# A change to a kernel

A Trainium2 kernel in raw Bass. Each change is traced through the code before it is run; then its result is given, and at the end why.

## The inputs

From the reference program:

~~~python
D_MODEL = 1024
BATCH = 1
SEQ = 256
DEPTH = 1
CHUNK = 64
D_MIX = D_MODEL
N_GROUPS = 4
GROUP_W = D_MIX // N_GROUPS
HEAD_DIM = 64
FOX_HEADS = GROUP_W // HEAD_DIM
FOX_DH = HEAD_DIM
Q_BLOCK = 128
FOX_BIAS_INIT = 2.0
GDN_HEADS = GROUP_W // HEAD_DIM
GDN_DK = HEAD_DIM
GDN_DV = HEAD_DIM
GDN_CONV = 4
HG_HEADS = GROUP_W // HEAD_DIM
HG_DK = HEAD_DIM
HG_DV = HEAD_DIM
HG_KW = HG_HEADS * HG_DK
GLA_HEADS = GROUP_W // HEAD_DIM
GLA_DV = HEAD_DIM
GLA_DK = HEAD_DIM // 2
GLA_KW = GLA_HEADS * GLA_DK
GLA_RANK = 16
GLA_NORM = 16.0
LA_BLOCK = 16
D_FF = ((8 * D_MODEL // 3 + 255) // 256) * 256
FFN_CONV = 3
EPS = 1e-6
IN_SIZES = (
    3 * GROUP_W, FOX_HEADS,
    3 * GROUP_W, GDN_HEADS, GDN_HEADS, GROUP_W,
    HG_KW, HG_KW, GROUP_W, GROUP_W,
    2 * GLA_KW, GROUP_W, GLA_RANK, GROUP_W,
)
IN_COLS = sum(IN_SIZES)
A_HEADS = 8
A_HEAD_DIM = 64
A_WIDTH = A_HEADS * A_HEAD_DIM
MOBA_BLOCK = 256
MOBA_TOPK = 3
MOBA_Q_CHUNK = 32
B_HEADS = 8
B_NOPE = 64
B_ROPE = 32
def setup_inputs(seed=0):
    out = dict(first_inputs(seed))
    for name, value in second_inputs(seed + 1).items():
        if name != "x":
            out[name + "_2"] = value
    return out
def setup_inputs(seed=0):
    import zlib
    import numpy as np
    out = dict(_drawn_inputs(seed))
    spreads = {}
    factors = {'fox_b_f': 19.006,
     'gla_b_gk': 4.737,
     'ffn_conv_b': 4.253,
     'mix_norm_g_2': 8.0,
     'q_norm_g_2': 8.0,
     'kv_norm_g_2': 8.0,
     'ffn_norm_g_2': 43.766,
     'final_norm_g_2': 7.497}
    for name, (base, spread) in spreads.items():
        noise = np.random.default_rng([zlib.crc32(name.encode()), seed]).standard_normal(out[name].shape)
        drawn = base * np.exp(spread * noise) if base else spread * noise
        out[name] = jnp.asarray(drawn.astype(out[name].dtype))
    for name, factor in factors.items():
        out[name] = (out[name] * factor).astype(out[name].dtype)
    return out
~~~

## The kernel

This version passes the check below. Parts that the changes do not touch are left out, as marked.

~~~python
import math
import numpy as np
import concourse.bass as bass
from concourse import mybir
F32 = mybir.dt.float32
F16 = mybir.dt.float16
I32 = mybir.dt.int32
U32 = mybir.dt.uint32
ALU = mybir.AluOpType
ACT = mybir.ActivationFunctionType
AX = mybir.AxisListType
DEBUG = ()
S = 256
D = 1024
DFF = 2816
EPS = 1e-6
BIG = 1e30
TWO_PI = 2.0 * math.pi
PI_A = 6.28125
PI_B = 0.00193500518798828125
PI_C = TWO_PI - PI_A - PI_B
ROUND = 12582912.0
SLOT = 2048
NSLOTS = 5
AHEAD = 10
FIRST = 8
W_UP = 64.0
X_UP = 16.0
G_UP = 1024.0
FIRST_COLS = [
# ... lines 31 to 37 left out
FIRST_AT = {}
# ... lines 39 to 43 left out
FIRST_GROUPS = [284, 512, 512, 512, 512, 512]
SECOND_GROUPS = [512] * 7 + [416]
NP2 = 4000
CONST_AT = {}
def constant_block():
    p = np.arange(128)[:, None]
    f = np.arange(128)[None, :]
    parts = []
    def put(name, a):
        CONST_AT[name] = (sum(x.shape[1] for x in parts), a.shape[1])
        parts.append(np.ascontiguousarray(a, dtype=np.float32))
# ... lines 55 to 57 left out
    put("iota", np.tile(np.arange(128.0), (128, 1)))
# ... lines 59 to 61 left out
    put("freq", np.tile(np.concatenate([freq_a, freq_b])[None, :], (128, 1)))
# ... lines 63 to 83 left out
CONSTS = constant_block()
NCONST = CONSTS.shape[1]
COLS = [("norm1", 8), ("norm2", 8), ("mix", 8), ("ffn", 8), ("qn", 2), ("kvn", 1), ("foxq", 1), ("foxk", 1),
        ("gconv", 24), ("fconv", 132), ("fbias", 44)]
COL_AT = {}
# ... lines 89 to 92 left out
NCOLS = _o
ROWS = [("foxo", 64), ("gdno", 64), ("hgo", 64), ("glao", 64), ("alog", 4), ("dtb", 4), ("foxb", 4), ("glab", 128)]
ROW_AT = {}
# ... lines 96 to 99 left out
NROWS = _o
def n_pieces(widths):
    return [(g, half, w) for g, w in enumerate(widths) for half in range(2)]
class Lane:
    def __init__(self, eng, sem):
        self.e = eng
        self.sem = sem
        self.n = 0
        self.past = {}
    def wait(self, *marks):
        for m in marks:
            if m is None:
                continue
            if type(m) is list:
                self.wait(*m)
                continue
            sem, value = m
            if self.past.get(id(sem), 0) < value:
                self.e.wait_ge(sem, value)
                self.past[id(sem)] = value
    def mark(self, ins):
        ins.then_inc(self.sem, 1)
        self.n += 1
        return (self.sem, self.n)
    def now(self):
        return (self.sem, self.n)
class Banks:
    def __init__(self, tensors, pe):
        self.free = [(t, None) for t in tensors]
        self.pe = pe
    def take(self):
        t, m = self.free.pop(0)
        self.pe.wait(m)
        return t
    def give(self, t, m):
        self.free.append((t, m))
class Ring:
    def __init__(self, lane, tensor, sems, loads):
        self.lane, self.tensor, self.sems, self.loads = lane, tensor, sems, loads
        self.issued = 0
        self.taken = 0
        self.freed = 0
        for _ in range(NSLOTS):
            self.issue(None)
    def issue(self, mark):
        if self.issued >= len(self.loads):
            return
        k = self.issued % NSLOTS
        src = self.loads[self.issued]
        self.lane.wait(mark)
        n = src.shape[1]
        self.lane.e.dma_start(self.tensor[:, k * SLOT:k * SLOT + n], src).then_inc(self.sems[k], 16)
        self.issued += 1
    def take(self):
        i = self.taken
        self.taken += 1
        k = i % NSLOTS
        n = self.loads[i].shape[1]
        return self.tensor[:, k * SLOT:k * SLOT + n], (self.sems[k], 16 * (i // NSLOTS + 1))
    def give(self, mark):
        self.freed += 1
        self.issue(mark)
class Splits:
    def __init__(self, ring, A, V, bufs, count):
        self.ring, self.A, self.V, self.bufs = ring, A, V, bufs
        self.count, self.filled, self.taken = count, 0, 0
        self.marks = []
        for _ in bufs:
            self.fill(None)
# ... lines 169 to 182 left out
    def take(self):
        self.taken += 1
        return self.marks[self.taken - 1]
    def give(self, mark):
        self.fill(mark)
class Arena:
    def __init__(self, tensor, size):
        self.t, self.size, self.at = tensor, size, 0
    def take(self, *shape):
        n = int(np.prod(shape))
        assert self.at + n <= self.size, (self.at, n, self.size)
        ap = self.t[:, self.at:self.at + n]
        self.at += n
        if len(shape) == 2:
            return ap.rearrange("p (a b) -> p a b", a=shape[0])
        if len(shape) == 3:
            return ap.rearrange("p (a b c) -> p a b c", a=shape[0], b=shape[1])
        return ap
    def reset(self):
        self.at = 0
def bc(ap, *shape):
    return ap.broadcast_to([ap.shape[0], *shape])
def program(nc, d, out, dbg):
    tensors = {}
    def sbuf(name, n, dt=F32):
        return nc.alloc_sbuf_tensor(name, [128, n], dt)
    V = Lane(nc.vector, nc.alloc_semaphore("vector_done"))
    A = Lane(nc.scalar, nc.alloc_semaphore("scalar_done"))
    P = Lane(nc.tensor, nc.alloc_semaphore("tensor_done"))
    G = Lane(nc.gpsimd, nc.alloc_semaphore("gpsimd_done"))
    Y = Lane(nc.sync, nc.alloc_semaphore("sync_done"))
    banks = Banks([nc.alloc_psum_tensor(f"bank{i}", [128, 512], F32) for i in range(8)], P)
# ... lines 215 to 217 left out
    X = sbuf("X", 2 * D)[:, :].rearrange("p (t n) -> p t n", t=2)
    HT = sbuf("HT", 2 * D)[:, :].rearrange("p (c n) -> p c n", c=8)
# ... lines 220 to 222 left out
    ARENA = 33920
    arena = Arena(sbuf("arena", ARENA), ARENA)
    def K(name):
        a, n = CONST_AT[name]
        return cst[:, a:a + n]
    def C(name, i=0, n=1):
        a, _ = COL_AT[name]
        return cols[:, a + i:a + i + n]
    def R(name):
        a, n = ROW_AT[name]
        return rows[:, a:a + n]
    ident = K("ident")
    ones = K("ones")
    s_in = nc.alloc_semaphore("inputs_landed")
    s_x = nc.alloc_semaphore("x_landed")
# ... lines 238 to 245 left out
    def list_loads(flat, sizes):
        at = 0
        for n in sizes:
            loads.append(flat[at:at + 128 * n].rearrange("(p n) -> p n", p=128))
            at += 128 * n
# ... lines 251 to 266 left out
    ring = Ring(Y, ring_t, [nc.alloc_semaphore(f"slot{i}_landed") for i in range(NSLOTS)], loads)
    for lane in (V, A, P, G):
        lane.wait(in_mark, x_mark)
    turn = [0]
    def copy_out(dst, src, after, scale=None):
        turn[0] += 1
        if turn[0] % 2:
            A.wait(after)
            if scale is None:
                return A.mark(nc.scalar.copy(dst, src))
            return A.mark(nc.scalar.activation(dst, src, ACT.Copy, scale=scale))
        V.wait(after)
        if scale is None:
            return V.mark(nc.vector.tensor_copy(dst, src))
        return V.mark(nc.vector.tensor_scalar(dst, src, scale, None, ALU.mult))
    def v(ins):
        return V.mark(ins)
    def a(ins):
        return A.mark(ins)
    nv, na, nt, ng = nc.vector, nc.scalar, nc.tensor, nc.gpsimd
    def power_mhalf(ap, after):
        n = ap.shape[-1]
        G.wait(after)
        return G.mark(ng.tensor_tensor(ap, ap, K("half")[:, 0:n], ALU.pow))
    def barrier():
        marks = [lane.now() for lane in (V, A, P, G)]
        for lane in (V, A, P, G):
            lane.wait(*marks)
        return marks
    def norm_to_T(src, src_mark, gain, dst):
# ... lines 297 to 330 left out
        return marks
    def split_buffers(n):
        return [tuple(arena.take(1024).bitcast(F16) for _ in range(2)) for _ in range(n)]
    def split_T(src, marks):
        chunks = src.shape[1]
        hi, lo = (arena.take(chunks * 128).bitcast(F16).rearrange("p (c n) -> p c n", c=chunks) for _ in range(2))
        done = []
        for t in range(2):
            for c0 in range(0, chunks, 4):
                at = (slice(None), slice(c0, c0 + 4), slice(t * 128, (t + 1) * 128))
                A.wait(marks)
                m = a(na.activation(hi[at], src[at], ACT.Copy, scale=X_UP))
                V.wait(m, marks)
                done.append(v(nv.scalar_tensor_tensor(out=lo[at], in0=src[at], scalar=X_UP, in1=hi[at],
                                                      op0=ALU.mult, op1=ALU.subtract)))
        return hi, lo, done
    UN = 1.0 / (W_UP * X_UP)
    def three(out_, stat, mov, start, stop):
        nt.matmul(out_, stat[0], mov[0], start=start, stop=False)
        nt.matmul(out_, stat[0], mov[1], start=False, stop=False)
        return nt.matmul(out_, stat[1], mov[0], start=False, stop=stop)
    def project_n(hT, h_marks, widths, sink, chunks=8, per=4, splits=None):
        for g, w in enumerate(widths):
            pieces = []
            for c0 in range(0, chunks, per):
                if splits:
                    h_, l_, m = splits.take()
                    pieces.append(([x_.rearrange("p (c n) -> p c n", n=w) for x_ in (h_, l_)], m))
                else:
                    ap, m = ring.take()
                    pieces.append((ap.rearrange("p (c n) -> p c n", n=w), m))
            for t in range(2):
                b = banks.take()
                P.wait(h_marks)
                ts_ = slice(t * 128, (t + 1) * 128)
                for c in range(chunks):
                    ap, m = pieces[c // per]
                    P.wait(m)
                    st, sp = c == 0, c == chunks - 1
                    if splits:
                        mm = three(b[:, 0:w], [x_[:, c, ts_] for x_ in hT], [x_[:, c % per, :] for x_ in ap], st, sp)
                    else:
                        mm = nt.matmul(b[:, 0:w], hT[:, c, ts_], ap[:, c % per, :], start=st, stop=sp)
                pm = P.mark(mm)
                if t == 1:
                    for _ in pieces:
                        (splits or ring).give(pm)
                sink(g, t, b, pm, UN if splits else None)
                yield
    def products_t(splits, n, hT, h_marks, sink):
        for i in range(n):
            h_, l_, m = splits.take()
            w = [x_.rearrange("p (c n) -> p c n", c=8) for x_ in (h_, l_)]
            b = banks.take()
            P.wait(m, h_marks)
            for k in range(2):
                for c in range(8):
                    mm = three(b[:, k * 256:(k + 1) * 256], [x_[:, c, k * 128:(k + 1) * 128] for x_ in w],
                               [x_[:, c, :] for x_ in hT], c == 0, c == 7)
            pm = P.mark(mm)
            splits.give(pm)
            sink(i, b, pm)
            yield
    def to_heads_T(srcs, after, dst, rows_n, scale=None):
        marks = []
        for k0 in range(0, len(srcs), 4):
            b = banks.take()
            P.wait(after)
            n = min(4, len(srcs) - k0)
            for k in range(n):
                tr = nt.transpose(b[0:rows_n, k * 128:(k + 1) * 128], srcs[k0 + k], ident)
            pm = P.mark(tr)
            cm = copy_out(dst[0:rows_n, k0:k0 + n, :],
                          b[0:rows_n, 0:n * 128].rearrange("p (k n) -> p k n", k=n), pm,
                          None if scale is None else scale[0:rows_n, :])
            banks.give(b, cm)
            marks.append(cm)
        return marks
    def head_rstd(src, n_heads, width, after, mean=True, scale=1.0, sq=None):
        if sq is None:
            sq = arena.take(2, n_heads * width)
# ... lines 412 to 424 left out
    def heads(ap, w=64):
        return ap.rearrange("p t (h w) -> p t h w", w=w)
    def over(sc, w=64):
        return sc.unsqueeze(3).broadcast_to([128, sc.shape[1], sc.shape[2], w])
    def out_norm(o, o_mark, gain, dst, gate=None, gate_mark=None):
# ... lines 430 to 434 left out
        last = dst if gate is None else o
# ... lines 436 to 442 left out
        return m
    def attention(n_heads, qT, kT, vN, scale, o, bias=None, ready=None):
        sums = tempo.take(2 * n_heads)
        mx = tempo.take(2 * n_heads)
# ... lines 447 to 452 left out
        for h in range(n_heads):
# ... lines 454 to 488 left out
            if h % 4 == 0:
                ob = banks.take()
            P.wait(cm)
            j = h % 4
            nt.matmul(ob[:, j * 64:(j + 1) * 64], pt[k][:, 0:128], vN(h, 0), start=True, stop=True)
# ... lines 494 to 511 left out
    marks_out = []
    def run(*gens):
        live = list(gens)
        while live:
            for g in list(live):
                try:
                    next(g)
                except StopIteration:
                    live.remove(g)
    def soft_terms(dst, x, after):
        V.wait(after)
        m = v(nv.scalar_tensor_tensor(out=dst, in0=x, scalar=-1.0, in1=x, op0=ALU.mult, op1=ALU.min))
        A.wait(m)
        m = a(na.activation(dst, dst, ACT.Exp))
        A.wait(m)
        return a(na.activation(dst, dst, ACT.Ln, bias=1.0))
    def log_sigmoid(dst, x, after):
        m = soft_terms(dst, x, after)
        V.wait(m)
        return v(nv.scalar_tensor_tensor(out=dst, in0=x, scalar=0.0, in1=dst, op0=ALU.min, op1=ALU.subtract))
    h_marks = norm_to_T(X, x_mark, "norm1", HT)
    arena.reset()
    barrier()
    P1 = arena.take(2, NP1)
    qkv = arena.take(2, 768)
    mixers_at = arena.at
    raw = arena.take(6, 259)
    conv = arena.take(6, 256)
    MIX = HT.rearrange("p c n -> p (c n)").rearrange("p (t n) -> p t n", t=2)
    p1_marks = [None] * 6
    def cols_of(name):
        at = FIRST_AT[name]
        return P1[:, :, at:at + dict(FIRST_COLS)[name]]
    V.wait()
    raw_zero = v(nv.memset(raw[:, :, 0:3], 0.0))
    state = {}
    def gdn_conv():
        cm = []
        def sink(piece, b, pm):
            A.wait(pm)
            m = a(na.activation(raw[:, 2 * piece:2 * piece + 2, 3:259], b[:, :].rearrange("p (k n) -> p k n", k=2),
                                ACT.Copy, scale=UN))
            banks.give(b, m)
            for k in range(2 * piece, 2 * piece + 2):
                V.wait(m, raw_zero)
                last = v(nv.tensor_scalar(conv[:, k, :], raw[:, k, 0:256], C("gconv", 4 * k), None, ALU.mult))
                for j in range(1, 4):
                    V.wait(last)
                    last = v(nv.scalar_tensor_tensor(out=conv[:, k, :], in0=raw[:, k, j:j + 256],
                                                     scalar=C("gconv", 4 * k + j), in1=conv[:, k, :],
                                                     op0=ALU.mult, op1=ALU.add))
                cm.append(last)
        yield from products_t(splits, 3, hs, hs_marks, sink)
        A.wait(cm[-1])
        sm = a(na.activation(conv, conv, ACT.Silu))
        for t in range(2):
            for k0 in (0, 4):
                n = min(4, 6 - k0)
                b = banks.take()
                P.wait(sm)
                for k in range(n):
                    tr = nt.transpose(b[:, k * 128:(k + 1) * 128], conv[:, k0 + k, t * 128:(t + 1) * 128], ident)
                pm = P.mark(tr)
                m = copy_out(qkv[:, t, k0 * 128:(k0 + n) * 128], b[:, 0:n * 128], pm)
                banks.give(b, m)
                state.setdefault("qkv", []).append(m)
                yield
    def first_projection(g0, h_, m_, groups, sp):
        def sink(g, t, b, pm, un):
            g += g0
            at = sum(FIRST_GROUPS[:g])
            w = FIRST_GROUPS[g]
            m = copy_out(P1[:, t, at:at + w], b[:, 0:w], pm, un)
            banks.give(b, m)
            p1_marks[g] = (p1_marks[g] or []) + [m]
        yield from project_n(h_, m_, groups, sink, splits=sp)
    h0, h1, hs_marks = split_T(HT, h_marks)
    hs = (h0, h1)
    splits = Splits(ring, A, V, split_buffers(4), 5)
    run(gdn_conv())
    run(first_projection(0, hs, hs_marks, FIRST_GROUPS[0:1], splits))
    first = first_projection(1, HT, h_marks, FIRST_GROUPS[1:], None)
    def gdn():
        q, k, vv = qkv[:, :, 0:256], qkv[:, :, 256:512], qkv[:, :, 512:768]
        offs = [[arena.take(4, 128) for _ in range(2)] for _ in range(2)]
        Yb = [arena.take(4, 128) for _ in range(2)]
        sq = arena.t[:, arena.at - 3072:arena.at - 2048].rearrange("p (t n) -> p t n", t=2)
        qk_r, m1 = head_rstd(qkv[:, :, 0:512], 8, 64, state["qkv"], mean=False, sq=sq)
        beta = tempo.take(2, 4)
        g = tempo.take(2, 4)
        sp = tempo.take(2, 4)
# ... lines 603 to 613 left out
        gm = v(nv.scalar_tensor_tensor(out=g, in0=sp, scalar=-1.0,
                                       in1=ea.unsqueeze(1).broadcast_to([128, 2, 4]),
                                       op0=ALU.mult, op1=ALU.mult))
        yield
        b = banks.take()
        P.wait(gm)
        for t in range(2):
            nt.matmul(b[:, t * 4:t * 4 + 4], K("tri64"), g[:, t, :], start=True, stop=True)
# ... lines 622 to 625 left out
        pm = P.mark(mm)
# ... lines 627 to 676 left out
        for t in range(2):
            V.wait(gm)
            m = v(nv.tensor_tensor(gt[t], K("tri64").unsqueeze(1).broadcast_to([128, 4, 128]),
                                   g[:, t, :].unsqueeze(2).broadcast_to([128, 4, 128]), ALU.mult))
# ... lines 681 to 693 left out
            AD = arena.take(4, 128)
            QK = arena.take(4, 128)
# ... lines 696 to 707 left out
        U = [arena.take(4, 128) for _ in range(2)]
        T = [arena.take(4, 128) for _ in range(2)]
# ... lines 710 to 712 left out
        def make_off(t, lev):
            AD, QK, m = tile[t]
            G.wait(m, off_free[t][lev - 2] if lev >= 2 else None)
            om[t][lev] = G.mark(ng.tensor_tensor(
                offs[t][lev % 2], AD, K(f"pair{lev}").unsqueeze(1).broadcast_to([128, 4, 128]), ALU.mult))
# ... lines 718 to 869 left out
    def decayed(nb, qT, kT, t_marks, loga, l_mark, vN, v_mark, hm, done):
# ... lines 871 to 877 left out
        AT = [arena.take(4, 128) for _ in range(2)]
        E = [arena.take(nb, 256) for _ in range(2)]
        Q = [arena.take(nb, 256) for _ in range(2)]
        Kl = [arena.take(4, 256) for _ in range(2)]
        q_free = [None, None]
        am = [None, None]
# ... lines 884 to 895 left out
        for lev in range(8):
# ... lines 897 to 920 left out
            if lev < 7:
                for t in range(2):
# ... lines 923 to 927 left out
                    pm = P.mark(mm)
                    V.wait(pm, am[t])
                    am[t] = v(nv.copy_predicated(
                        AT[t], K(f"pair{lev}").bitcast(I32).unsqueeze(1).broadcast_to([128, 4, 128]),
                        b[:, :].rearrange("p (h n) -> p h n", h=4)))
                    banks.give(b, am[t])
            else:
                XT = arena.take(4, 128)
# ... lines 936 to 945 left out
        b = banks.take()
        P.wait(am, xm, v_mark)
        for h in range(4):
            nt.matmul(b[:, h * 64:(h + 1) * 64], AT[0][:, h, :], vN[:, 0, h * 64:(h + 1) * 64], start=True, stop=True)
# ... lines 950 to 953 left out
        pm = P.mark(mm)
# ... lines 955 to 977 left out
        gm = a(na.activation(g, cols_of("hg_g"), ACT.Silu))
        def done(o, m):
            state["mix2"] = out_norm(o, m, "hgo", MIX[:, :, 512:768], g, gm)
# ... lines 981 to 986 left out
        pm = P.mark(tr)
# ... lines 988 to 998 left out
        pm = P.mark(mm)
# ... lines 1000 to 1017 left out
        gm = a(na.activation(g, cols_of("gla_g"), ACT.Silu))
        def done(o, m):
            state["mix3"] = out_norm(o, m, "glao", MIX[:, :, 768:1024], g, gm)
# ... lines 1021 to 1023 left out
        at = FIRST_AT["fox_q"]
# ... lines 1025 to 1038 left out
        cm = []
        for h0 in (0, 2):
# ... lines 1041 to 1060 left out
    s_gk = nc.alloc_semaphore("w_gk_landed")
    def fox_after_projection():
        yield from first
        yield from fox()
    barrier()
    arena.at = mixers_at
    run(gdn(), fox_after_projection())
    barrier()
    arena.at = mixers_at
    run(hgrn(), gla())
    mix_marks = [state["mix0"], state["mix1"], state["mix2"], state["mix3"]]
    def whole_T(src, after, dst, chunks):
        marks = []
        for t in range(2):
            for c0 in range(0, chunks, 4):
                n = min(4, chunks - c0)
                b = banks.take()
                P.wait(after)
                for i in range(n):
                    tr = nt.transpose(b[:, i * 128:(i + 1) * 128], src[:, t, (c0 + i) * 128:(c0 + i + 1) * 128], ident)
                pm = P.mark(tr)
                m = copy_out(dst[:, c0:c0 + n, t * 128:(t + 1) * 128],
                             b[:, 0:n * 128].rearrange("p (c n) -> p c n", c=n), pm)
                banks.give(b, m)
                marks.append(m)
        return marks
    x_marks = []
    def add_to_x(g, t, b, pm, un):
        V.wait(pm)
        x_ = X[:, t, g * 512:(g + 1) * 512]
        m = v(nv.scalar_tensor_tensor(out=x_, in0=b[:, :], scalar=un, in1=x_, op0=ALU.mult, op1=ALU.add))
        banks.give(b, m)
        x_marks.append(m)
    def dump(name, ap, marks):
        if name in dbg:
            s = nc.alloc_semaphore("dbg_" + name)
            A.wait(marks)
            nc.scalar.dma_start(dbg[name], ap).then_inc(s, 16)
            A.wait((s, 16))
    dump("mix", MIX, mix_marks)
    barrier()
    arena.reset()
    MT = arena.take(8, 256)
    splits = Splits(ring, A, V, split_buffers(4), 4)
    mT = whole_T(MIX, mix_marks, MT, 8)
    h0, h1, hs_marks = split_T(MT, mT)
    run(project_n((h0, h1), hs_marks, [512, 512], add_to_x, splits=splits))
    barrier()
    arena.reset()
    tempo.reset()
    h_marks = norm_to_T(X, x_marks, "norm2", HT)
    barrier()
    arena.reset()
    act = arena.take(22, 256)
    raws = [arena.take(2, 258) for _ in range(4)]
    us = [arena.take(2, 256) for _ in range(4)]
    zs = [v(nv.memset(r[:, :, 0:2], 0.0)) for r in raws]
    us_free = [None] * 4
    act_marks = []
    ah, al = (arena.take(22 * 128).bitcast(F16).rearrange("p (c n) -> p c n", c=22) for _ in range(2))
    splits = Splits(ring, A, V, split_buffers(4), 33)
    h0, h1, hs_marks = split_T(HT, h_marks)
    def ffn_sink(i, b, pm):
        r, u_ = raws[i % 4], us[i % 4]
        A.wait(pm, zs[i % 4], us_free[i % 4])
        m = a(na.activation(r[:, :, 2:258], b[:, :].rearrange("p (k n) -> p k n", k=2), ACT.Copy, scale=UN))
        banks.give(b, m)
        for k in range(2):
            blk = i + 22 * k
            V.wait(m, us_free[i % 4])
            last = v(nv.tensor_scalar(u_[:, k, :], r[:, k, 0:256], C("fconv", 3 * blk), C("fbias", blk),
                                      ALU.mult, ALU.add))
            for j in (1, 2):
                V.wait(last)
                last = v(nv.scalar_tensor_tensor(out=u_[:, k, :], in0=r[:, k, j:j + 256],
                                                 scalar=C("fconv", 3 * blk + j), in1=u_[:, k, :],
                                                 op0=ALU.mult, op1=ALU.add))
            if k == 0:
                A.wait(last)
                sm = a(na.activation(u_[:, 0, :], u_[:, 0, :], ACT.Silu))
        G.wait(sm, last)
        gm = G.mark(ng.tensor_tensor(act[:, i, :], u_[:, 0, :], u_[:, 1, :], ALU.mult))
        us_free[i % 4] = gm
        A.wait(gm)
        m = a(na.activation(ah[:, i, :], act[:, i, :], ACT.Copy, scale=X_UP))
        V.wait(m)
        act_marks.append(v(nv.scalar_tensor_tensor(out=al[:, i, :], in0=act[:, i, :], scalar=X_UP, in1=ah[:, i, :],
                                                   op0=ALU.mult, op1=ALU.subtract)))
    run(products_t(splits, 22, (h0, h1), hs_marks, ffn_sink))
    xb = [banks.take() for _ in range(4)]
    for q in range(11):
        h_, l_, m = splits.take()
        w = [x_.rearrange("p (c n) -> p c n", c=2) for x_ in (h_, l_)]
        P.wait(m)
        for c in range(2):
            k = 2 * q + c
            P.wait(act_marks[k])
            for t in range(2):
                for hf in range(2):
                    mm = three(xb[2 * t + hf][:, :], [x_[:, k, t * 128:(t + 1) * 128] for x_ in (ah, al)],
                               [x_[:, c, hf * 512:(hf + 1) * 512] for x_ in w], k == 0, k == 21)
        pm = P.mark(mm)
        splits.give(pm)
    x_marks.clear()
    for t in range(2):
        for hf in range(2):
            add_to_x(hf, t, xb[2 * t + hf], pm, UN)
    barrier()
    arena.reset()
    tempo.reset()
    dump("x1", X, x_marks)
    h_marks = norm_to_T(X, x_marks, "mix", HT)
    barrier()
    arena.reset()
# ... lines 1175 to 1178 left out
    s_pos = nc.alloc_semaphore("positions_landed")
# ... lines 1180 to 1210 left out
    p2_marks = []
    def sink2(g, t, b, pm, un):
        g += second_at[0]
        w = SECOND_GROUPS[g]
        m = copy_out(P2[:, t, g * 512:g * 512 + w], b[:, 0:w], pm, un)
        banks.give(b, m)
        p2_marks.append(m)
# ... lines 1218 to 1236 left out
    before = arena.at
    splits = Splits(ring, A, V, split_buffers(4), 8)
    h0, h1, hs_marks = split_T(HT, h_marks)
    run(project_n((h0, h1), hs_marks, SECOND_GROUPS[0:4], sink2, splits=splits))
    barrier()
    arena.at = before
    second_at[0] = 4
    second = project_n(HT, h_marks, SECOND_GROUPS[4:], sink2)
    def moba():
        m = [rope(t, P2[:, :, 0:1024], 16, 64, 0, 32, 0, p2_marks[0:4]) for t in range(2)]
        qT, kT = arena.take(16, 128), arena.take(16, 128)
        q, k = P2[:, :, 0:512], P2[:, :, 512:1024]
        tm = to_heads_T([q[:, t, h * 64:(h + 1) * 64] for h in range(8) for t in range(2)], m, qT, 64)
        yield
        tm += to_heads_T([k[:, t, h * 64:(h + 1) * 64] for h in range(8) for t in range(2)], m, kT, 64)
        yield
        yield from attention(8, lambda h: qT[0:64, 2 * h:2 * h + 2, :].rearrange("p t n -> p (t n)"),
                             lambda h: kT[0:64, 2 * h:2 * h + 2, :].rearrange("p t n -> p (t n)"),
                             lambda h, t: P2[:, t, 1024 + h * 64:1024 + (h + 1) * 64], 0.125, YA,
                             ready=[tm, p2_marks[4:6]])
        state["ya"] = marks_out[-1]
    def latent():
# ... lines 1259 to 1264 left out
        s_lat = nc.alloc_semaphore("latent_weights_landed")
# ... lines 1266 to 1273 left out
        cm = []
# ... lines 1275 to 1288 left out
        QN = arena.take(2, 768)
        KV = arena.take(2, 1024)
        KF = arena.take(2, 768)
        wq = wq.rearrange("p (c n) -> p c n", c=2)
        qm, kvm = [], []
        for t in range(2):
            for g0, gw in ((0, 384), (384, 384)):
                b = banks.take()
                P.wait(cm, wqm)
                for c in range(2):
                    mm = nt.matmul(b[:, 0:gw], cT[:, c, t * 128:(t + 1) * 128], wq[:, c, g0:g0 + gw],
# ... lines 1300 to 1305 left out
        for t in range(2):
            for g0 in (0, 512):
                b = banks.take()
                P.wait(cm, wkm)
                mm = nt.matmul(b[:, :], cT[:, 2, t * 128:(t + 1) * 128], wkv[:, g0:g0 + 512], start=True, stop=True)
                pm = P.mark(mm)
# ... lines 1312 to 1330 left out
        yield
        yield from attention(8, lambda h: qT[0:96, 2 * h:2 * h + 2, :].rearrange("p t n -> p (t n)"),
                             lambda h: kT[0:96, 2 * h:2 * h + 2, :].rearrange("p t n -> p (t n)"),
                             lambda h, t: KV[:, t, h * 128 + 64:(h + 1) * 128], 1.0 / math.sqrt(96.0), YB,
                             ready=[tm, kvm])
        state["yb"] = marks_out[-1]
    YA, YB = arena.take(2, 512), arena.take(2, 512)
    assert arena.at - before == 2048
    run(moba(), latent(), second)
    dump("ya", YA, state["ya"])
    dump("yb", YB, state["yb"])
    gates = P2[:, :, 1952:4000]
    A.wait(p2_marks)
    gm = a(na.activation(gates, gates, ACT.Sigmoid))
    barrier()
    arena.at = before
    YA, YB = arena.take(2, 512), arena.take(2, 512)
    splits = Splits(ring, A, V, split_buffers(4), 8)
    yT = HT
    ya_T = whole_T(YA, state["ya"], yT[:, 0:4, :], 4)
    ya_h, ya_l, ya_m = split_T(yT[:, 0:4, :], ya_T)
    yb_T = whole_T(YB, state["yb"], yT[:, 4:8, :], 4)
    yb_h, yb_l, yb_m = split_T(yT[:, 4:8, :], yb_T)
    merged = gates[:, :, 0:1024]
    mm_marks = []
    def sink_a(g, t, b, pm, un):
        V.wait(pm, gm)
        ap = gates[:, t, g * 512:(g + 1) * 512]
        m_ = v(nv.scalar_tensor_tensor(out=ap, in0=b[:, :], scalar=un, in1=ap, op0=ALU.mult, op1=ALU.mult))
        banks.give(b, m_)
        mm_marks.append(m_)
    def sink_b(g, t, b, pm, un):
        V.wait(pm, gm)
        ap = gates[:, t, 1024 + g * 512:1024 + (g + 1) * 512]
        m_ = v(nv.scalar_tensor_tensor(out=ap, in0=b[:, :], scalar=un, in1=ap, op0=ALU.mult, op1=ALU.mult))
        banks.give(b, m_)
        V.wait(m_, mm_marks)
        dst = gates[:, t, g * 512:(g + 1) * 512]
        mm_marks.append(v(nv.tensor_tensor(dst, dst, ap, ALU.add)))
    run(project_n((ya_h, ya_l), ya_m, [512, 512], sink_a, chunks=4, per=4, splits=splits))
    run(project_n((yb_h, yb_l), yb_m, [512, 512], sink_b, chunks=4, per=4, splits=splits))
    A.wait(yb_m)
    V.wait(yb_m, P.now())
    A.wait(P.now())
    mT = whole_T(merged, mm_marks, HT, 8)
    x_marks.clear()
    h0, h1, hs_marks = split_T(HT, mT)
    run(project_n((h0, h1), hs_marks, [512, 512], add_to_x, splits=splits))
    barrier()
    arena.reset()
    tempo.reset()
    dump("x3", X, x_marks)
    main_E = [arena.take(2, 256) for _ in range(AHEAD)]
    xh, xl = (arena.take(1024).bitcast(F16).rearrange("p (c n) -> p c n", c=8) for _ in range(2))
    slots16 = arena.take(512).bitcast(F16).rearrange("p (k n) -> p k n", k=4)
    Wh = [arena.take(256).bitcast(F16).rearrange("p (j n) -> p j n", j=2) for _ in range(2)]
    Wl = [arena.take(256).bitcast(F16).rearrange("p (j n) -> p j n", j=2) for _ in range(2)]
# ... lines 1388 to 1390 left out
    h_marks = norm_to_T(X, x_marks, "ffn", HT)
    arena.at = shared_at
    GW = [arena.take(32, 256)]
# ... lines 1394 to 1398 left out
    arena.at = first_E_at
    first_E = [arena.take(2, 256) for _ in range(FIRST)]
    arena.at = topk_at
    def E_of(q):
        return first_E[q] if q < FIRST else main_E[(q - FIRST) % AHEAD]
    at0, _ = CONST_AT["causal"]
# ... lines 1405 to 1410 left out
    for t in range(2):
        for c0 in (0, 4):
            at = (slice(None), slice(c0, c0 + 4), slice(t * 128, (t + 1) * 128))
            A.wait(h_marks)
            m = a(na.activation(xh[at], HT[at], ACT.Copy, scale=X_UP))
            V.wait(m, h_marks)
            x_split.append(v(nv.scalar_tensor_tensor(out=xl[at], in0=HT[at], scalar=X_UP, in1=xh[at],
                                                     op0=ALU.mult, op1=ALU.subtract)))
# ... lines 1419 to 1422 left out
    splits = Splits(ring, A, V, split_buffers(4), 8)
    def query_sink(i, b, pm):
        m_ = copy_out(qT[:, 2 * i:2 * i + 2, :], b[:, :].rearrange("p (k n) -> p k n", k=2), pm, UN)
        banks.give(b, m_)
        q_marks.append(m_)
    run(products_t(splits, 8, (xh, xl), x_split, query_sink))
    barrier()
    arena.at = after_q
# ... lines 1431 to 1463 left out
    def top16(values, val, ix, spare):
        m_ = v(nv.max(val[:, 0:8], values))
        V.wait(m_)
        v(nv.max_index(ix[:, 0:8].bitcast(U32), val[:, 0:8], values))
        m_ = v(nv.match_replace(spare, val[:, 0:8], values, -3.0e38))
        V.wait(m_)
        m_ = v(nv.max(val[:, 8:16], spare))
        V.wait(m_)
        return v(nv.max_index(ix[:, 8:16].bitcast(U32), val[:, 8:16], spare))
    slot_marks = [None, None]
# ... lines 1474 to 1538 left out
    def weigh(Q, s, relay=False):
# ... lines 1540 to 1579 left out
        yield
    def gelu(q, b, um, scale):
        e = E_of(q)
        A.wait(um, w_marks.get(q - AHEAD) if q >= FIRST + AHEAD else None)
        m = a(na.activation(e, b[:, :].rearrange("p (j n) -> p j n", j=2), ACT.Gelu, scale=scale))
        banks.give(b, m)
        return m
# ... lines 1587 to 1602 left out
    def all_of(*gens):
        for g in gens:
            yield from g
# ... lines 1606 to 1613 left out
    def split(ap, mark, hi, lo, free):
        A.wait(mark, free)
        m_ = a(na.activation(hi, ap, ACT.Copy, scale=W_UP))
        V.wait(m_, free)
        return v(nv.scalar_tensor_tensor(out=lo, in0=ap, scalar=W_UP, in1=hi, op0=ALU.mult, op1=ALU.subtract))
    def prepare(n):
        k = n % 2
        ap, m_ = ring.take()
# ... lines 1622 to 1628 left out
        Q = n // 16
        G.wait(e_marks[n], gw_marks[Q % 2])
        m_ = G.mark(ng.tensor_tensor(e, e, GW[Q % 2][:, 2 * (n % 16):2 * (n % 16) + 2, :], ALU.mult))
        A.wait(m_, wb_free[k])
        hm = a(na.copy(Wh[k], e))
        G.wait(hm, wb_free[k])
        w_marks[n] = G.mark(ng.tensor_tensor(Wl[k], e, Wh[k], ALU.subtract))
    prepare(0)
    for q in range(64):
        k = q % 2
        Q = q // 16
# ... lines 1640 to 1671 left out
        pm = P.mark(mm)
# ... lines 1673 to 1678 left out
        for hf in range(2):
# ... lines 1680 to 1686 left out
    s_fg = nc.alloc_semaphore("final_gain_landed")
    A.wait(V.now())
    nc.scalar.dma_start(gain, d["final_g"]).then_inc(s_fg, 16)
    res = arena.t[:, D:3 * D].rearrange("p (t n) -> p t n", t=2)
# ... lines 1691 to 1700 left out
    s_out = nc.alloc_semaphore("out_stored")
# ... lines 1702 to 1706 left out
    Y.wait((s_out, 32))
def lay_n(w, widths, per=4):
    chunks = w.shape[0] // 128
    v = w.reshape(chunks, 128, -1)
    flat, at = [], 0
    for g in widths:
        for c0 in range(0, chunks, per):
            flat.append(v[c0:c0 + per, :, at:at + g].transpose(1, 0, 2).ravel())
        at += g
    return np.concatenate(flat)
def kernel(**inputs):
# ... lines 1718 to 1724 left out
    at, part = 0, {}
# ... lines 1726 to 1729 left out
    def col(a, k):
        return np.ascontiguousarray(a.reshape(k, 128).T)
    def pad(a):
        return np.concatenate([a, np.zeros(128 - a.size, a.dtype)])[:, None]
    gconv = x["gdn_conv_w"][0].reshape(4, 6, 128).transpose(2, 1, 0).reshape(128, 24)
    fconv = x["ffn_conv_w"][0].reshape(3, 44, 128).transpose(2, 1, 0).reshape(128, 132)
# ... lines 1736 to 1746 left out
    arrays = {
# ... lines 1748 to 1750 left out
        "rows": np.tile(row[None, :], (128, 1)),
# ... lines 1752 to 1768 left out
        "final_g": np.tile(x["final_norm_g_2"][None, :], (128, 1)),
# ... lines 1770 to 1772 left out
    for name, arr in arrays.items():
        arr = np.ascontiguousarray(arr)
        sent[f"in_{name}"] = arr
        d[name] = nc.dram_tensor(f"in_{name}", arr.shape, mybir.dt.from_np(arr.dtype), kind="ExternalInput").ap()
    out = nc.dram_tensor("out_0", (1, S, D), F32, kind="ExternalOutput").ap()
    dbg = {n: nc.dram_tensor("dbg_" + n, (128, 2, w), F32, kind="ExternalOutput").ap() for n, w in DEBUG}
# ... lines 1779 to 1782 left out
~~~

## The check

Each version is built for the chip and then run in the instruction-level simulator with its race detector on. The run must end, and the outputs must be finite and agree with the reference within bounds. A version can fail by a data race, a semaphore race, a deadlock, NaN or inf, wrong values, a read of memory that it has not written, or a refusal by the build. The simulator fills memory that was never written with NaN and refuses most reads of bytes that still belong to an earlier tile.

## Change 1, to the kernel above

~~~diff
--- before.py
+++ after.py
@@ -372,24 +372,27 @@
                     else:
                         mm = nt.matmul(b[:, 0:w], hT[:, c, ts_], ap[:, c % per, :], start=st, stop=sp)
                 pm = P.mark(mm)
+                sink(g, t, b, pm, UN if splits else None)
                 if t == 1:
                     for _ in pieces:
                         (splits or ring).give(pm)
-                sink(g, t, b, pm, UN if splits else None)
                 yield
-    def products_t(splits, n, hT, h_marks, sink):
+    def products_t(source, n, hT, h_marks, sink):
         for i in range(n):
-            h_, l_, m = splits.take()
-            w = [x_.rearrange("p (c n) -> p c n", c=8) for x_ in (h_, l_)]
+            *parts, m = source.take()
+            w = [x_.rearrange("p (c n) -> p c n", c=8) for x_ in parts]
             b = banks.take()
             P.wait(m, h_marks)
             for k in range(2):
+                o_, cols_ = b[:, k * 256:(k + 1) * 256], slice(k * 128, (k + 1) * 128)
                 for c in range(8):
-                    mm = three(b[:, k * 256:(k + 1) * 256], [x_[:, c, k * 128:(k + 1) * 128] for x_ in w],
-                               [x_[:, c, :] for x_ in hT], c == 0, c == 7)
+                    if len(w) == 2:
+                        mm = three(o_, [x_[:, c, cols_] for x_ in w], [x_[:, c, :] for x_ in hT], c == 0, c == 7)
+                    else:
+                        mm = nt.matmul(o_, w[0][:, c, cols_], hT[:, c, :], start=(c == 0), stop=(c == 7))
             pm = P.mark(mm)
-            splits.give(pm)
             sink(i, b, pm)
+            source.give(pm)
             yield
     def to_heads_T(srcs, after, dst, rows_n, scale=None):
         marks = []
@@ -535,33 +538,31 @@
     P1 = arena.take(2, NP1)
     qkv = arena.take(2, 768)
     mixers_at = arena.at
-    raw = arena.take(6, 259)
     conv = arena.take(6, 256)
     MIX = HT.rearrange("p c n -> p (c n)").rearrange("p (t n) -> p t n", t=2)
     p1_marks = [None] * 6
     def cols_of(name):
         at = FIRST_AT[name]
         return P1[:, :, at:at + dict(FIRST_COLS)[name]]
-    V.wait()
-    raw_zero = v(nv.memset(raw[:, :, 0:3], 0.0))
     state = {}
     def gdn_conv():
         cm = []
         def sink(piece, b, pm):
             A.wait(pm)
-            m = a(na.activation(raw[:, 2 * piece:2 * piece + 2, 3:259], b[:, :].rearrange("p (k n) -> p k n", k=2),
-                                ACT.Copy, scale=UN))
-            banks.give(b, m)
-            for k in range(2 * piece, 2 * piece + 2):
-                V.wait(m, raw_zero)
-                last = v(nv.tensor_scalar(conv[:, k, :], raw[:, k, 0:256], C("gconv", 4 * k), None, ALU.mult))
-                for j in range(1, 4):
-                    V.wait(last)
-                    last = v(nv.scalar_tensor_tensor(out=conv[:, k, :], in0=raw[:, k, j:j + 256],
-                                                     scalar=C("gconv", 4 * k + j), in1=conv[:, k, :],
+            for k in range(2):
+                i, at = 2 * piece + k, k * 256
+                am = a(na.activation(conv[:, i, :], b[:, at:at + 256], ACT.Copy, scale=C("gconv", 4 * i + 3)))
+            for k in range(2):
+                i, at = 2 * piece + k, k * 256
+                last = am
+                for j in (1, 2, 3):
+                    V.wait(pm, last)
+                    last = v(nv.scalar_tensor_tensor(out=conv[:, i, j:256], in0=b[:, at:at + 256 - j],
+                                                     scalar=C("gconv", 4 * i + 3 - j), in1=conv[:, i, j:256],
                                                      op0=ALU.mult, op1=ALU.add))
-                cm.append(last)
-        yield from products_t(splits, 3, hs, hs_marks, sink)
+            banks.give(b, last)
+            cm.append(last)
+        yield from products_t(ring, 3, HT, h_marks, sink)
         A.wait(cm[-1])
         sm = a(na.activation(conv, conv, ACT.Silu))
         for t in range(2):
@@ -576,21 +577,18 @@
                 banks.give(b, m)
                 state.setdefault("qkv", []).append(m)
                 yield
-    def first_projection(g0, h_, m_, groups, sp):
+    def first_projection():
         def sink(g, t, b, pm, un):
-            g += g0
             at = sum(FIRST_GROUPS[:g])
             w = FIRST_GROUPS[g]
-            m = copy_out(P1[:, t, at:at + w], b[:, 0:w], pm, un)
+            m = copy_out(P1[:, t, at:at + w], b[:, 0:w], pm)
             banks.give(b, m)
             p1_marks[g] = (p1_marks[g] or []) + [m]
-        yield from project_n(h_, m_, groups, sink, splits=sp)
-    h0, h1, hs_marks = split_T(HT, h_marks)
-    hs = (h0, h1)
-    splits = Splits(ring, A, V, split_buffers(4), 5)
+        yield from project_n(HT, h_marks, FIRST_GROUPS, sink)
+    first = first_projection()
     run(gdn_conv())
-    run(first_projection(0, hs, hs_marks, FIRST_GROUPS[0:1], splits))
-    first = first_projection(1, HT, h_marks, FIRST_GROUPS[1:], None)
+    next(first)
+    next(first)
     def gdn():
         q, k, vv = qkv[:, :, 0:256], qkv[:, :, 256:512], qkv[:, :, 512:768]
         offs = [[arena.take(4, 128) for _ in range(2)] for _ in range(2)]
@@ -1087,8 +1085,7 @@
     x_marks = []
     def add_to_x(g, t, b, pm, un):
         V.wait(pm)
-        x_ = X[:, t, g * 512:(g + 1) * 512]
-        m = v(nv.scalar_tensor_tensor(out=x_, in0=b[:, :], scalar=un, in1=x_, op0=ALU.mult, op1=ALU.add))
+        m = v(nv.tensor_tensor(X[:, t, g * 512:(g + 1) * 512], X[:, t, g * 512:(g + 1) * 512], b[:, :], ALU.add))
         banks.give(b, m)
         x_marks.append(m)
     def dump(name, ap, marks):
@@ -1101,10 +1098,8 @@
     barrier()
     arena.reset()
     MT = arena.take(8, 256)
-    splits = Splits(ring, A, V, split_buffers(4), 4)
     mT = whole_T(MIX, mix_marks, MT, 8)
-    h0, h1, hs_marks = split_T(MT, mT)
-    run(project_n((h0, h1), hs_marks, [512, 512], add_to_x, splits=splits))
+    run(project_n(MT, mT, [512, 512], add_to_x))
     barrier()
     arena.reset()
     tempo.reset()
@@ -1112,59 +1107,56 @@
     barrier()
     arena.reset()
     act = arena.take(22, 256)
-    raws = [arena.take(2, 258) for _ in range(4)]
     us = [arena.take(2, 256) for _ in range(4)]
-    zs = [v(nv.memset(r[:, :, 0:2], 0.0)) for r in raws]
     us_free = [None] * 4
     act_marks = []
-    ah, al = (arena.take(22 * 128).bitcast(F16).rearrange("p (c n) -> p c n", c=22) for _ in range(2))
-    splits = Splits(ring, A, V, split_buffers(4), 33)
+    splits = Splits(ring, A, V, split_buffers(4), 22)
     h0, h1, hs_marks = split_T(HT, h_marks)
+    taps = C("fconv", 0, 132)
+    tap_mark = v(nv.tensor_scalar(taps, taps, UN, None, ALU.mult))
     def ffn_sink(i, b, pm):
-        r, u_ = raws[i % 4], us[i % 4]
-        A.wait(pm, zs[i % 4], us_free[i % 4])
-        m = a(na.activation(r[:, :, 2:258], b[:, :].rearrange("p (k n) -> p k n", k=2), ACT.Copy, scale=UN))
-        banks.give(b, m)
+        u_ = us[i % 4]
+        A.wait(pm, us_free[i % 4], tap_mark)
         for k in range(2):
-            blk = i + 22 * k
-            V.wait(m, us_free[i % 4])
-            last = v(nv.tensor_scalar(u_[:, k, :], r[:, k, 0:256], C("fconv", 3 * blk), C("fbias", blk),
-                                      ALU.mult, ALU.add))
+            blk, at = i + 22 * k, k * 256
+            am = a(na.activation(u_[:, k, :], b[:, at:at + 256], ACT.Identity, scale=C("fconv", 3 * blk + 2),
+                                 bias=C("fbias", blk)))
+        for k in range(2):
+            blk, at = i + 22 * k, k * 256
+            last = am
             for j in (1, 2):
-                V.wait(last)
-                last = v(nv.scalar_tensor_tensor(out=u_[:, k, :], in0=r[:, k, j:j + 256],
-                                                 scalar=C("fconv", 3 * blk + j), in1=u_[:, k, :],
+                V.wait(pm, last)
+                last = v(nv.scalar_tensor_tensor(out=u_[:, k, j:256], in0=b[:, at:at + 256 - j],
+                                                 scalar=C("fconv", 3 * blk + 2 - j), in1=u_[:, k, j:256],
                                                  op0=ALU.mult, op1=ALU.add))
             if k == 0:
-                A.wait(last)
-                sm = a(na.activation(u_[:, 0, :], u_[:, 0, :], ACT.Silu))
+                first = last
+        banks.give(b, last)
+        A.wait(first)
+        sm = a(na.activation(u_[:, 0, :], u_[:, 0, :], ACT.Silu))
         G.wait(sm, last)
         gm = G.mark(ng.tensor_tensor(act[:, i, :], u_[:, 0, :], u_[:, 1, :], ALU.mult))
         us_free[i % 4] = gm
-        A.wait(gm)
-        m = a(na.activation(ah[:, i, :], act[:, i, :], ACT.Copy, scale=X_UP))
-        V.wait(m)
-        act_marks.append(v(nv.scalar_tensor_tensor(out=al[:, i, :], in0=act[:, i, :], scalar=X_UP, in1=ah[:, i, :],
-                                                   op0=ALU.mult, op1=ALU.subtract)))
+        act_marks.append(gm)
     run(products_t(splits, 22, (h0, h1), hs_marks, ffn_sink))
     xb = [banks.take() for _ in range(4)]
     for q in range(11):
-        h_, l_, m = splits.take()
-        w = [x_.rearrange("p (c n) -> p c n", c=2) for x_ in (h_, l_)]
+        ap, m = ring.take()
+        w = ap.rearrange("p (c n) -> p c n", c=2)
         P.wait(m)
         for c in range(2):
             k = 2 * q + c
             P.wait(act_marks[k])
             for t in range(2):
                 for hf in range(2):
-                    mm = three(xb[2 * t + hf][:, :], [x_[:, k, t * 128:(t + 1) * 128] for x_ in (ah, al)],
-                               [x_[:, c, hf * 512:(hf + 1) * 512] for x_ in w], k == 0, k == 21)
+                    mm = nt.matmul(xb[2 * t + hf][:, :], act[:, k, t * 128:(t + 1) * 128],
+                                   w[:, c, hf * 512:(hf + 1) * 512], start=(k == 0), stop=(k == 21))
         pm = P.mark(mm)
-        splits.give(pm)
+        ring.give(pm)
     x_marks.clear()
     for t in range(2):
         for hf in range(2):
-            add_to_x(hf, t, xb[2 * t + hf], pm, UN)
+            add_to_x(hf, t, xb[2 * t + hf], pm, None)
     barrier()
     arena.reset()
     tempo.reset()
@@ -1335,7 +1327,6 @@
                              ready=[tm, kvm])
         state["yb"] = marks_out[-1]
     YA, YB = arena.take(2, 512), arena.take(2, 512)
-    assert arena.at - before == 2048
     run(moba(), latent(), second)
     dump("ya", YA, state["ya"])
     dump("yb", YB, state["yb"])
@@ -1343,39 +1334,32 @@
     A.wait(p2_marks)
     gm = a(na.activation(gates, gates, ACT.Sigmoid))
     barrier()
-    arena.at = before
-    YA, YB = arena.take(2, 512), arena.take(2, 512)
-    splits = Splits(ring, A, V, split_buffers(4), 8)
     yT = HT
-    ya_T = whole_T(YA, state["ya"], yT[:, 0:4, :], 4)
-    ya_h, ya_l, ya_m = split_T(yT[:, 0:4, :], ya_T)
-    yb_T = whole_T(YB, state["yb"], yT[:, 4:8, :], 4)
-    yb_h, yb_l, yb_m = split_T(yT[:, 4:8, :], yb_T)
+    m = whole_T(YA, state["ya"], yT[:, 0:4, :], 4) + whole_T(YB, state["yb"], yT[:, 4:8, :], 4)
     merged = gates[:, :, 0:1024]
     mm_marks = []
     def sink_a(g, t, b, pm, un):
         V.wait(pm, gm)
         ap = gates[:, t, g * 512:(g + 1) * 512]
-        m_ = v(nv.scalar_tensor_tensor(out=ap, in0=b[:, :], scalar=un, in1=ap, op0=ALU.mult, op1=ALU.mult))
+        m_ = v(nv.tensor_tensor(ap, ap, b[:, :], ALU.mult))
         banks.give(b, m_)
         mm_marks.append(m_)
     def sink_b(g, t, b, pm, un):
         V.wait(pm, gm)
         ap = gates[:, t, 1024 + g * 512:1024 + (g + 1) * 512]
-        m_ = v(nv.scalar_tensor_tensor(out=ap, in0=b[:, :], scalar=un, in1=ap, op0=ALU.mult, op1=ALU.mult))
+        m_ = v(nv.tensor_tensor(ap, ap, b[:, :], ALU.mult))
         banks.give(b, m_)
         V.wait(m_, mm_marks)
         dst = gates[:, t, g * 512:(g + 1) * 512]
         mm_marks.append(v(nv.tensor_tensor(dst, dst, ap, ALU.add)))
-    run(project_n((ya_h, ya_l), ya_m, [512, 512], sink_a, chunks=4, per=4, splits=splits))
-    run(project_n((yb_h, yb_l), yb_m, [512, 512], sink_b, chunks=4, per=4, splits=splits))
-    A.wait(yb_m)
-    V.wait(yb_m, P.now())
-    A.wait(P.now())
+    run(project_n(yT[:, 0:4, :], m, [512, 512], sink_a, chunks=4, per=4))
+    run(project_n(yT[:, 4:8, :], m, [512, 512], sink_b, chunks=4, per=4))
+    P_done = P.now()
+    A.wait(P_done)
+    V.wait(P_done)
     mT = whole_T(merged, mm_marks, HT, 8)
     x_marks.clear()
-    h0, h1, hs_marks = split_T(HT, mT)
-    run(project_n((h0, h1), hs_marks, [512, 512], add_to_x, splits=splits))
+    run(project_n(HT, mT, [512, 512], add_to_x))
     barrier()
     arena.reset()
     tempo.reset()
~~~

### Trace

1. The diff in order.
 - `project_n`: `sink` moves ahead of the gives.
 - `products_t`: takes two parts or one, and runs `three` or a plain fp32 matmul; `sink` also precedes give.
 - First phase: `raw` and its memset go. The conv reads its PSUM bank directly and the weights come from `ring`. `first_projection` covers all six groups.
 - `add_to_x`: plain add, no `un`.
 - Output projection: fp32 from `MT`.
 - FFN: taps scaled by `UN` in place, conv read from PSUM, `ah`/`al` removed, splits count 33 to 22, down projection from `ring`.
 - Second block: the assert goes, `YA`/`YB` are not retaken, the sinks multiply directly, and projections read `HT` in fp32.

2. Does `sink` before give create a wait cycle? With `ring`, give puts `self.lane.wait(mark)` and a load on Y, needing only `pm`. With `splits`, give calls `fill(mark)`, partly left out, which queues scalar and vector work. At product 0 of the FFN the scalar queue then holds: two activations on `pm`, Silu on `first`, then the refill. The vector queue holds: taps on `am`, then the refill. Tensor work for products 1 to 3 uses the other buffers, already filled. No queue waits on something behind itself.

3. Does `*parts, m = source.take()` fit both sources? `Ring.take` returns `(ap, (sem, value))`, so `parts` has one entry and `m` is the mark. Splits yields two and a mark. A [128, 2048] load rearranged with c=8 gives n=256; slices 0:128 and 128:256 are in range. Trip k=1 starts a second group in the same bank with `start=(c == 0)`; on the PSUM page this clears bits but not data, and group k=0 has finished by then. Closed.

4. Are ring loads consumed in the same order? Before, the first splits took 5: three conv pieces and two of group 0. Now `products_t(ring, 3, ...)` takes loads 0 to 2 and the first `next(first)` takes 3 and 4. Slot 0 is reloaded by the give of load 0, so load 5 is waited for at 16*(5//5+1)=32, and Y waits for `pm` first, which lies behind the wait for 16. The FFN takes 22 through splits, then 11 directly; total 33 as before. The output projection takes 2 groups of 2 pieces, 4 as before; the last phase 2+2+4=8. All agree. The stop test inside `fill` is left out, but `count` carries 22.

5. Is the gdn convolution the same function? Before: the sum over j of w_j x[n+j-3], with three zero columns. Now the activation writes all 256 columns with tap 3. For j=1, `conv[:, i, 1:256]` adds `b[:, at:at+255]` times tap 2; j=3 adds tap 0 to columns 3:256 from 253 columns. Columns 0 to 2 lose only zero terms. No column of `conv` is read unwritten. `UN` vanishes because neither `HT` nor the ring weights are scaled.

6. Can scalar and vector engines meet in bank `b`? The PSUM page makes even two reads of one bank and quadrant a collision. The activations for k=0 and k=1 are both issued before the vector loop, and `am` is left holding the mark of k=1. For k=0, `last = am`, then `V.wait(pm, last)`: the vector engine starts after both reads. ScalarE is strict FIFO and the increment rides on the second activation. Closed by that wait. `banks.give(b, last)` hands over the mark of the k=1, j=3 tap, behind all reads.

7. Vector read-after-write in place: each tap waits for `last`, its predecessor's own mark, which the DRAIN warning on the VectorE page requires. The Silu over all of `conv` waits for `cm[-1]`, the last vector mark, which itself lies behind the last activation.

8. Does `mixers_at` move? It is set before `raw` in both versions, so it stays. `conv` slides down onto it; gdn's `offs` overlays it later, after `barrier()`, by which time the conv transposes are marked on P. `next(first)` twice runs group 0 for t=0 and t=1, so ten steps remain as before for groups 1 to 5. `MIX` aliases `HT`, and the interleaving with later mixer writes is unchanged in step count; parts of the mixers are left out.

9. FFN taps: `taps` is 132 contiguous columns; blk reaches 43, index 3*43+2=131. The bank holds 1024 times the value, so Identity with scale w·`UN` and bias `fbias` gives w·x + bias; the bias is rightly unscaled. `UN` is a power of two, so exact. Who orders the scaled taps before their reads? Scalar: `A.wait(pm, us_free[i % 4], tap_mark)`. Vector: it waits for `am`, which follows that. The affine on ScalarE accepts [128,1] pointers for both operands.

10. FFN reuse: at i=4, `us[0]` is rewritten after `us_free[0]`, the GpSimd mark of product 0. Does the vector engine lose its own wait? It writes only after `am`, behind the scalar wait. `first` inside `ffn_sink` is local and set at k=0; Silu waits on it, and GpSimd waits for `sm` and `last`. The outer generator `first` is untouched. GpSimd touches SBUF only.

11. Down projection: `act[:, k, ...]` in fp32 against `w[:, c, ...]`, both fp32, with P waiting for `act_marks[k]`, the GpSimd mark writing that block. Four accumulations use four separate banks, so `start` clears no other group. k=21 closes with `stop`. The final `add_to_x` gets `un=None`, now unused.

12. Vector operands: `tensor_tensor(X, X, b)`, `tensor_tensor(ap, ap, b)` and the taps each have one PSUM tensor input, within the page's limit of one.

13. Second block: `YA`, `YB` are taken at `before` and filled by attention; without the reset they stay valid. `barrier()` precedes the copies into `HT`, so `second`'s matmuls on `HT` are finished. `m` joins all marks of both halves. Before `whole_T(merged, ..., HT, 8)` overwrites `HT`, `A.wait(P_done)` and `V.wait(P_done)` cover both projections. `P.wait(mm_marks)` covers the merge.

14. Precision: plain fp32 products replace fp16 pairs, as groups 1 to 5 already did, so accuracy should not fall. Arena use only shrinks.

15. Nothing found breaks. The riskiest new access is the shared read of the conv banks by two engines, closed by `V.wait(pm, last)` with `last = am`. Some doubt stays with the left-out `fill` and mixers. The forecast is a pass.

Verdict before the run: it passes the check (chance of passing: 90 in 100).

### Result

The version passed the check.

## Why change 1 passed

A near version failed with a data race:

~~~text
PsumBankConflict: PSUM bank conflict (core 0): DVE READ(bank3) and the earlier Activation READ(bank3) both use PSUM bank 3, partitions 0-31, and nothing orders them: the earlier instruction is Activation instruction #124 and engine DVE is only synchronized with Activation instructions through #123.
Prior Instruction I-2064 : ACT Activation out=[dt.float32@arena_set+5888:[[33920, 128], [1, 256]]] in=[dt.float32@bank3_set+256:[[512, 128], [1, 256]], dt.float32@cols_set+215:[[237, 128], [1, 1]], dt.float32@cols_set+129:[[237, 128], [1, 1]], 0] func=ActivationFunctionType.Identity  update:S[scalar_done]++1
[cut]
~~~

From that version to this one (the hunks that bear on the fault; 2 others are left out):

~~~diff
--- before.py
+++ after.py
@@ -1128,9 +1117,12 @@
     def ffn_sink(i, b, pm):
         u_ = us[i % 4]
+        A.wait(pm, us_free[i % 4], tap_mark)
         for k in range(2):
             blk, at = i + 22 * k, k * 256
-            A.wait(pm, us_free[i % 4], tap_mark)
-            last = a(na.activation(u_[:, k, :], b[:, at:at + 256], ACT.Identity, scale=C("fconv", 3 * blk + 2),
-                                   bias=C("fbias", blk)))
+            am = a(na.activation(u_[:, k, :], b[:, at:at + 256], ACT.Identity, scale=C("fconv", 3 * blk + 2),
+                                 bias=C("fbias", blk)))
+        for k in range(2):
+            blk, at = i + 22 * k, k * 256
+            last = am
             for j in (1, 2):
                 V.wait(pm, last)
~~~

The place where this could most easily have broken is the FFN convolution, where ScalarE and VectorE now read one PSUM bank directly. `ffn_sink` first issues both Identity activations. The second loop then sets `last = am`, the k=1 activation's mark, so `V.wait(pm, last)` holds even the k=0 taps until both ScalarE reads are done.

The near version issued each k's activation and taps in one loop, so the k=0 taps waited only for the k=0 activation. Its message gives Activation #124 reading `bank3_set+256`, the k=1 half, with VectorE synchronized only through #123. The output `arena_set+5888` is 22*256+256, which is `us[0]`, k=1. Column 129 is 61+3*22+2 (`fconv`) and 215 is 193+22 (`fbias`), so this is product 0, blk 22. The DVE instruction is not printed, but the k=1 taps wait for #124 itself, so a read synchronized only through #123, the k=0 activation, is a k=0 tap.

The two halves use disjoint columns, but the rule from the PSUM page, and the message, is bank and quadrant, reads against reads included. `banks.give(b, last)` then hands the bank back only after the final tap, which lies behind every read of it.

The trace in hindsight. The forecast was right. Step 6 decided it: it found that `am` holds the k=1 mark when `V.wait(pm, last)` runs, and the near version's message shows what happens without that wait in the FFN form of the same loop. 

Steps 2, 4, 5 and 9 rest partly on the left-out body of `fill`, step 3 on left-out load sizes, and step 8 on left-out mixer lines. The pass settles for the simulator the closing doubt about `fill` and the mixers. On step 14 it shows only that the values stay within the bounds, not that accuracy did not fall. It shows nothing about a run on the chip (not run).

To carry over. When a copy out of PSUM is replaced by two engines reading the bank directly, check that each read by the second engine is ordered against every read the first engine makes of that bank and quadrant, not only against the read of its own columns.
